# A change to a kernel

A Trainium2 kernel in raw Bass. Each change is traced through the code before it is run; then its result is given, and at the end why.

## The inputs

From the reference program:

~~~python
D_MODEL = 1024
BATCH = 1
SEQ = 512
DEPTH = 1
DEC_BATCH = 8
DEC_SEQ = 4
PAST_LEN = 2048
PAGE_SIZE = 128
D_MIX = D_MODEL
D_HGRN = D_MIX // 2
H_HGRN = 4
DK_HGRN = D_HGRN // H_HGRN
DV_HGRN = D_HGRN // H_HGRN
D_FOX = D_MIX - D_HGRN
H_FOX = 8
DH_FOX = D_FOX // H_FOX
D_FF = 2816
CHUNK_HGRN = 64
Q_BLOCK = 128
EPS = 1e-6
TINY = 1e-30
NEG = -1e30
D_IN = 4 * D_HGRN + 3 * D_FOX + H_FOX
kernel_name = 'hymba_hgrn2_fox_macaron_step'
_drawn_inputs = setup_inputs
def setup_inputs(seed: int = 0) -> dict:
    key = jax.random.key(seed)
    ks = jax.random.split(key, 24)
    n_pages = PAST_LEN // PAGE_SIZE
    n_used = DEC_BATCH * n_pages
    n_pool = n_used + max(1, n_used // 4)
    nrm = jax.random.normal
    f32 = jnp.float32
    page_table = jax.random.permutation(ks[0], n_pool)[:n_used].reshape(DEC_BATCH, n_pages).astype(jnp.int32)
    return {
        'x_prompt': nrm(ks[1], (BATCH, SEQ, D_MODEL), f32),
        'x_sample': nrm(ks[2], (DEC_BATCH, DEC_SEQ, D_MODEL), f32),
        'cache_k': nrm(ks[3], (DEPTH, n_pool, PAGE_SIZE, H_FOX, DH_FOX), f32),
        'cache_v': nrm(ks[4], (DEPTH, n_pool, PAGE_SIZE, H_FOX, DH_FOX), f32),
        'cache_logf': jax.nn.log_sigmoid(3.0 + nrm(ks[5], (DEPTH, n_pool, PAGE_SIZE, H_FOX), f32)),
        'state_hgrn': 0.5 * nrm(ks[6], (DEPTH, DEC_BATCH, H_HGRN, DK_HGRN, DV_HGRN), f32),
        'page_table': page_table,
        'norm_ffn1': 1.0 + 0.02 * nrm(ks[7], (DEPTH, D_MODEL), f32),
        'ffn1_w_in': nrm(ks[8], (DEPTH, D_MODEL, 2 * D_FF), f32) * D_MODEL ** -0.5,
        'ffn1_w_out': nrm(ks[9], (DEPTH, D_FF, D_MODEL), f32) * D_FF ** -0.5,
        'norm_mix': 1.0 + 0.02 * nrm(ks[10], (DEPTH, D_MODEL), f32),
        'w_in_mix': nrm(ks[11], (DEPTH, D_MODEL, D_IN), f32) * D_MODEL ** -0.5,
        'hgrn_lb': nrm(ks[12], (DEPTH, D_HGRN), f32),
        'fox_f_bias': 3.0 + 0.5 * nrm(ks[13], (DEPTH, H_FOX), f32),
        'hgrn_out_gain': 1.0 + 0.02 * nrm(ks[14], (DEPTH, D_HGRN), f32),
        'fox_out_gain': 1.0 + 0.02 * nrm(ks[15], (DEPTH, D_FOX), f32),
        'w_out_mix': nrm(ks[16], (DEPTH, D_MIX, D_MODEL), f32) * D_MIX ** -0.5,
        'norm_ffn2': 1.0 + 0.02 * nrm(ks[17], (DEPTH, D_MODEL), f32),
        'ffn2_w_in': nrm(ks[18], (DEPTH, D_MODEL, 2 * D_FF), f32) * D_MODEL ** -0.5,
        'ffn2_w_out': nrm(ks[19], (DEPTH, D_FF, D_MODEL), f32) * D_FF ** -0.5,
        'norm_final': 1.0 + 0.02 * nrm(ks[20], (D_MODEL,), f32),
    }
def setup_inputs(seed=0):
    import zlib
    import numpy as np
    out = dict(_drawn_inputs(seed))
    spreads = {}
    factors = {'norm_ffn1': 4.959,
     'hgrn_out_gain': 8.0,
     'fox_out_gain': 5.144,
     'norm_ffn2': 8.0,
     'norm_final': 2.963}
    for name, (base, spread) in spreads.items():
        noise = np.random.default_rng([zlib.crc32(name.encode()), seed]).standard_normal(out[name].shape)
        drawn = base * np.exp(spread * noise) if base else spread * noise
        out[name] = __import__('jax').numpy.asarray(drawn.astype(out[name].dtype))
    for name, factor in factors.items():
        out[name] = (out[name] * factor).astype(out[name].dtype)
    return out
~~~

## The kernel

This version passes the check below. Parts that the changes do not touch are left out, as marked.

~~~python
from contextlib import ExitStack
import numpy as np
import concourse.bass as bass
from concourse import mybir
F32 = mybir.dt.float32
F32R = mybir.dt.float32r
I32 = mybir.dt.int32
U8 = mybir.dt.uint8
ACT = mybir.ActivationFunctionType
ALU = mybir.AluOpType
AX_X = mybir.AxisListType.X
ds = bass.ds
P = 128
# ... lines 14 to 17 left out
SEQ = 512
DB, DS_ = 8, 4
NS = DB * DS_
T = SEQ + NS
HALF = T // 2
TT = SEQ // P
D_FF = 2816
KD = D // P
KF = D_FF // P
CHUNKS = (12, 10)
H_HG, H_FX, DH = 4, 8, 64
D_HG = D_FX = 512
D_IN = 4 * D_HG + 3 * D_FX + H_FX
MIX_TILES = (4 * D_HG + 3 * D_FX) // P
PAGES, PAGE, N_POOL = 16, 128, 160
PAST = PAGES * PAGE
UC = 2 * P
SLOT = max(CHUNKS) * UC
SCALE = DH ** -0.5
assert sum(CHUNKS) == KF and all(c % 2 == 0 for c in CHUNKS) and SEQ % P == 0
def build(nc, io):
    y_prompt, y_sample, k_prompt, v_prompt, lf_prompt, s_prompt, k_sample, v_sample, lf_sample, s_sample = io["outs"]
    ctx = ExitStack()
    with ctx:
        ROW = 4 * T
# ... lines 43 to 48 left out
        def at(name, shape, dt, offset):
            size = int(np.prod(shape[1:])) * (1 if dt == U8 else 4)
            assert offset + size <= END, (name, offset + size, END)
            return nc.alloc_sbuf_tensor_at(name, shape, dt, offset=offset)
        top = [C0]
        def const(name, shape, dt=F32):
            t = at(name, shape, dt, top[0])
            top[0] += (int(np.prod(shape[1:])) * (1 if dt == U8 else 4) + 31) // 32 * 32
            return t
# ... lines 58 to 66 left out
        pT = at("mix_projT", [P, MIX_TILES, T], F32, Z0 + 2 * KD * ROW)
# ... lines 68 to 83 left out
        RSTD_AT = top[0]
# ... lines 85 to 89 left out
        MS_AT = top[0]
# ... lines 91 to 93 left out
        root = sq
        y_warm = at("act_warm_out", [P, 1], F32, MS_AT)
        ident = const("ident", [P, P])
# ... lines 97 to 102 left out
        ps = ctx.enter_context(nc.psum_tensor("ps", [P, 8, 512], F32))
# ... lines 104 to 157 left out
        Y_ROWS = [slice(0, P)] * TT + [slice(P - NS, P)]
# ... lines 159 to 166 left out
        T_G, T_F, T_I, T_Q, T_FQ, T_FK, T_FV = (4 * n for n in range(7))
# ... lines 168 to 210 left out
        def mix_prologue(dve):
# ... lines 212 to 228 left out
            nc.vector.tensor_tensor(lb[:, :], hg_lb[:, :], hg_lb[:, :], ALU.subtract).then_inc(lb_step, 1)
# ... lines 230 to 234 left out
            nc.vector.tensor_tensor(lb[:, :], lb[:, :], lb[:, :], ALU.subtract).then_inc(lb_step, 1)
            dve.wait_ge(lb_step, 5)
            nc.vector.tensor_scalar(one_lb[:, :], lb[:, :], -1.0, 1.0, ALU.mult, ALU.add).then_inc(lb_step, 1)
        def make_mix_consts(pool):
# ... lines 239 to 270 left out
            nc.gpsimd.affine_select(two_heads[:, :].rearrange("p (a c) -> p a c", c=DH), two_heads[:, :].rearrange(
                "p (a c) -> p a c", c=DH), pattern=[[DH, 2], [0, DH]], compare_op=ALU.is_ge, fill=0.0, base=DH - 1,
# ... lines 273 to 278 left out
        class Steps:
            def __init__(self, name, steps):
                self.sem, self.steps = sem(name), steps.split()
            def after(self, step, turn=0):
                return turn * len(self.steps) + (self.steps.index(step) + 1)
        SETS, SET_PAGES = 4, 4
        HP = PAGE // 2
        K_RING, V_RING = 3, 6
        HEAD_AT = [2 + 9 * i for i in range(H_HG)]
        FOX_AT = 43
        UNIT_TILES = ((0, 1), (2,), (3,))
# ... lines 290 to 296 stand in the diff
        def unit_at(u):
            return FOX_AT + u + u // 6
        def value_turn(b, half, k):
            if b == DB - 1:
                return 8 * b + (9 if half == 0 else 11) + k // 2
            return 8 * b + (9 if half == 0 else 13) + k
# ... lines 303 to 321 left out
        M_AT = [RING + n * 4 * SLOT for n in range(6)]
        G_AT = [a + 4 * KD * UC for a in M_AT]
        class Area:
            def __init__(self, start, size):
                self.top, self.end = start, start + size
            def take(self, name, shape, dt=F32):
                t = at(name, shape, dt, self.top)
                self.top += (int(np.prod(shape[1:])) * 4 + 31) // 32 * 32
                assert self.top <= self.end, (name, self.top - self.end)
                return t
        def row(n):
            return Z0 + n * ROW
# ... lines 334 to 336 left out
        area = Area(M_AT[4], 4 * KD * UC)
        d_sfx = [area.take(f"d_suffix{n}", [P, 4 * PAGE]) for n in range(2)]
        d_p = area.take("d_prob", [P, 4 * PAGE])
        tmp = area.take("mix_tmp", [P, SEQ])
        area = Area(M_AT[5], 4 * KD * UC)
        d_pT = [area.take(f"d_probT{n}", [P, 2, 4, 2 * NR]) for n in range(2)]
        d_o = area.take("d_out", [P, D_FX])
        d_q = [area.take(f"d_queries{n}", [P, NJ * (NR + 2)]) for n in range(2)]
        d_pn = area.take("d_prob_new", [NR, NS])
        d_pTn = [area.take("d_probT_new0", [3 * NS, P], F32R), const("d_probT_new1", [3 * NS, P], F32R)]
        fx_z, fx_t, fx_lf = (at(f"forget_{n}", [H_FX, T], F32, a)
                             for n, a in (("z", RSTD_AT), ("t", MS_AT), ("log", SUMSQ_AT)))
        fx_cum = ffT
        lf_nat = const("lf_nat", [P, TT + 1, H_FX])
        area = Area(row(0), 8 * ROW)
        h_K = [area.take(f"h_k{n}", [P, SEQ]) for n in range(2)]
        h_Q = [area.take(f"h_q{n}", [P, SEQ]) for n in range(2)]
        h_T = area.take("h_totals", [P, SEQ])
        h_v = area.take("h_values", [P, TT, P])
        h_sc = [area.take(f"h_scores{n}", [P, SEQ]) for n in range(2)]
        h_ss, h_ms, h_r, h_t = (area.take(f"h_norm_{n}", [P, TT]) for n in ("sum", "mean", "root", "step"))
        s_F = area.take("s_f", [P, H_HG * NS])
        h_near = const("h_near_scores", [P, TT, NS])
        h_kn = at("h_k_nat", [P, TT, P], F32, RSTD_AT)
        h_S = at("h_states", [P, TT, P], F32, MS_AT)
        area = Area(row(8), 4 * ROW)
        s_S0 = area.take("s_states", [P, H_HG, DB // 2, P])
        s_o = area.take("s_out", [P, P])
        area = Area(row(12), 4 * ROW)
        s_vw = [area.take(f"s_v_wide{n}", [3 * NS, DB // 2, P], F32R) for n in range(2)]
        s_v = area.take("s_v_nat", [3 * NS, H_HG * P], F32R)
        s_kn = area.take("s_k_nat", [3 * NS, H_HG * P], F32R)
        s_y = area.take("s_y", [P, P])
        LATER_AT = top[0]
        d_later = const("d_later_pages", [P, P])
        s_K = at("s_k", [P, H_HG * NS], F32, LATER_AT)
        s_Q = const("s_q", [P, H_HG * NS])
        s_T2, s_T4 = const("s_totals2", [P, H_HG * NS // 2]), const("s_totals4", [P, H_HG * NS // 4])
        s_sc = const("s_scores", [2 * NS, H_HG * NS])
        s_ss, s_ms, s_r, s_t = (const(f"s_norm_{n}", [P, 1]) for n in ("sum", "mean", "root", "step"))
# ... lines 377 to 384 stand in the diff
        prob = [area.take(f"prob{j}", [P, SEQ]) for j in range(2)]
        probT = [area.take(f"probT{j}", [P, SEQ]) for j in range(2)]
        fx_nmax, fx_sum = (area.take(f"fx_{n}", [P, 2, TT]) for n in ("neg_max", "sum"))
        fx_inv = area.take("fx_inv", [P, TT])
        fn_ss, fn_ms, fn_r, fn_t = (area.take(f"fx_norm_{n}", [P, TT, 2]) for n in ("sum", "mean", "root", "step"))
        oF = pT
        fs_q, fs_m, fs_r = (at(f"sample_norm_{n}", [P, NJ, NS], F32, row(2 * KD + T_I) + 4 * P * n) for n in range(3))
# ... lines 392 to 395 left out
        HIGHS, NEW = slice(0, 3 * NS), slice(2 * NR, 3 * NR)
# ... lines 397 to 417 left out
        h_pe = Steps("hg_pe", "vt kt state out yt")
        h_act = Steps("hg_act", "near0 near1 near2 near3 v kn sq0 sq1 sq2 sq3 ln root y0 y1 y2 y3")
        hS_step, hn_v, hfin = sem("hg_state_step"), sem("hg_norm_v"), sem("hg_final")
        S_stored, Sn_stored = sem("S_stored"), sem("Sn_stored")
# ... lines 422 to 430 left out
        aug_const = sem("aug_const")
        q_staged, k_staged = sem("q_staged"), sem("k_staged_s")
        head_rows = sem("head_rows")
        mask_wide = sem("mask_wide")
        fs_done, fs_max, fs_exp = (sem(n) for n in ("fs_done", "fs_max", "fs_exp"))
# ... lines 436 to 469 left out
        def later_pages_tensor(pe):
            pe.wait_ge(lf_scan, H_FX + 1)
            pe.wait_ge(mix_consts, 1)
            pe.matmul(LATER, d_later[:, :], d_tot[:, :], start=True, stop=True, skip_group_check=True).then_inc(tot_done, 1)
# ... lines 474 to 476 left out
        def suffix_vector(dve):
            dve.wait_ge(lf_scan, H_FX + 2)
            nc.vector.tensor_tensor(d_inc[:, :, :], d_tot[:, :].rearrange("p (h o) -> p h o", o=1)
                                    .to_broadcast([P, H_FX, PAGE]), d_inc[:, :, :], ALU.subtract).then_inc(suf_ready, 1)
# ... lines 481 to 578 left out
        def mix_stores_waited(sp):
# ... lines 580 to 583 left out
            sp.wait_ge(S_stored, 16 * H_HG)
# ... lines 585 to 603 left out
        def levels_tensor(pe, x):
            def blocks(lhs, rhs, level):
                reach = 2 ** max(level - NEAR, 0)
                for c in range(TT):
                    for g in range(4):
# ... lines 609 to 614 left out
                        mm = pe.matmul(ps[g * NS:(g + 1) * NS, B_L, out], lhs[:, k], rhs[:, q], start=True, stop=True,
                                       skip_group_check=True)
# ... lines 617 to 630 left out
        def heads_tensor(pe, x):
            for i in range(H_HG):
                n = x - HEAD_AT[i]
                if n == 6:
# ... lines 635 to 638 left out
                    mm.then_inc(h_pe.sem, 1)
                if n == 7:
# ... lines 641 to 644 left out
                    mm.then_inc(h_pe.sem, 1)
                if n == 8:
                    pe.wait_ge(h_act.sem, h_act.after("kn", i))
                    for c in range(TT):
                        mm = pe.matmul(ps[:, B_C, c * P:(c + 1) * P], h_kn[:, c, :], h_v[:, c, :], start=True, stop=True,
                                       skip_group_check=True)
                    mm.then_inc(h_pe.sem, 1)
                if n == 10:
# ... lines 653 to 655 left out
                    for c in range(TT):
                        o = ps[:, B_C, c * P:(c + 1) * P]
                        mm = pe.matmul(o, h_sc[i % 2][:, c * P:(c + 1) * P], h_v[:, c, :], start=True, stop=(c == 0),
                                       skip_group_check=True)
                        if c:
                            mm = pe.matmul(o, h_Q[i % 2][:, c * P:(c + 1) * P], h_S[:, c - 1, :], start=False, stop=True,
                                           skip_group_check=True)
                    mm.then_inc(h_pe.sem, 1)
                if n == 13:
# ... lines 665 to 667 left out
                    mm.then_inc(h_pe.sem, 1)
        def states_tensor(pe, x):
            def went(step):
                return s_pe.sem, 1
            def cross(hb, step, free):
                pe.wait_ge(s_dve.sem, s_dve.after(free))
                pe.wait_ge(S0_landed[hb], 16 * H_HG)
                for h in range(H_HG):
                    mm = pe.matmul(ps[h * NS:(h + 1) * NS, B_D, :], s_Q[:, h * NS:(h + 1) * NS],
                                   s_S0[:, h, :, :].rearrange("k b v -> k (b v)"), start=True, stop=True,
                                   skip_group_check=True)
                mm.then_inc(*went(step))
# ... lines 680 to 683 left out
            if x == 1:
                pe.wait_ge(s_act.sem, s_act.after("v"))
                pe.wait_ge(s_dve.sem, s_dve.after("q"))
                for h in range(H_HG):
                    s = slice(h * NS, (h + 1) * NS)
                    pe.matmul(ps[0:NS, B_D, h * NS:(h + 1) * NS], s_K[:, s], pT[:, T_Q + h, SEQ:T], start=True, stop=True,
                              skip_group_check=True)
                    mm = pe.matmul(ps[0:NS, B_D, P + h * NS:P + (h + 1) * NS], s_K[:, s], s_Q[:, s], start=True, stop=True,
                                   skip_group_check=True)
                mm.then_inc(*went("lv0"))
            if x == 3:
                pe.wait_ge(s_dve.sem, s_dve.after("t2"))
                for h in range(H_HG):
                    s = slice(h * NS, (h + 1) * NS)
                    mm = pe.matmul(ps[0:NS, B_D, h * NS:(h + 1) * NS], s_K[:, s], s_Q[:, s], start=True, stop=True,
                                   skip_group_check=True)
# ... lines 700 to 713 left out
            for hb in range(2):
                h = x - STATE_AT[hb]
                if 0 <= h < H_HG:
# ... lines 717 to 723 left out
                    pe.matmul(ps[:, B_D, :], s_kn[:, h * P:(h + 1) * P],
                              s_vw[h % 2][:, :, :].rearrange("t b v -> t (b v)"), start=True, stop=True,
                              skip_group_check=True).then_inc(*went(f"st{hb}{h}"))
            if x == 13:
                pe.wait_ge(s_dve.sem, s_dve.after("S03"))
                pe.wait_ge(s_act.sem, s_act.after("sc"))
                for h in range(H_HG):
                    mm = pe.matmul(ps[h * NS:(h + 1) * NS, B_D, 0:P], s_sc[:, h * NS:(h + 1) * NS],
                                   s_v[0:2 * NS, h * P:(h + 1) * P].bitcast(F32), start=True, stop=True,
                                   skip_group_check=True)
# ... lines 734 to 736 left out
            if x == 29:
                pe.wait_ge(s_act.sem, s_act.after("y"))
                pe.wait_ge(s_dve.sem, s_dve.after("S13"))
                pe.transpose(ps[:, B_D, 0:P], s_y[:, :], ident[:, :]).then_inc(*went("y"))
            c = x - KV_AT
            if 0 <= c < 2 * TT + 1:
                if c:
                    pe.wait_ge(kv_copied, c)
                else:
                    pe.wait_ge(s_dve.sem, s_dve.after("gain"))
                src, i = (T_FK, c) if c < TT + 1 else (T_FV, c - TT - 1)
                n = N_TOK[i]
# ... lines 749 to 754 stand in the diff
                    continue
# ... lines 756 to 772 stand in the diff
                h, r = divmod(u, 3)
                tiles = UNIT_TILES[r]
                if x == unit_at(u) + 3:
                    pe.wait_ge(fpt_copied, u + 1)
                    if r == 0:
                        if h:
# ... lines 779 to 782 left out
                    for t in tiles:
                        for s in range(t + 1):
                            for g in range(4):
                                rows = slice(g * NS, (g + 1) * NS)
                                mm = pe.matmul(ps[rows, B_C, t * DH:(t + 1) * DH],
                                               probT[u % 2][:, k * P + g * NS:k * P + (g + 1) * NS],
                                               v_nat[:, s, h * DH:(h + 1) * DH], start=(s == 0), stop=(s == t),
                                               skip_group_check=True)
# ... lines 791 to 840 left out
        def rows_tensor(pe, x):
            b, i = divmod(x, 8)
            if x == 3:
                pe.wait_ge(dc_step, 1)
                pe.wait_ge(fx_step, 6)
                pe.matmul(ps[:, B_M, M_CUM:M_CUM + NS], d_e8[:, :], fx_cum[:, SEQ:T], start=True, stop=True,
                          skip_group_check=True)
# ... lines 848 to 905 left out
        def products_tensor(pe, x):
            def scores(y, k):
# ... lines 908 to 910 left out
                for q in range(2):
                    g = 2 * half + q
                    c0 = (k * SET_PAGES + 2 * q) * HP
                    keys = d_kT[:, y % 2, :, c0:c0 + 2 * HP].rearrange("p r (m c) -> p m r c", c=HP)
                    mm = pe.matmul(ps[g * NR:(g + 1) * NR, B_S, pp * 2 * PAGE:(pp + 1) * 2 * PAGE],
                                   d_q[b % 2][:, j * NR:(j + 1) * NR], keys, start=(j == 0), stop=(j == NJ - 1),
                                   skip_group_check=True)
                mm.then_inc(qk_done, 1)
            def values(w, b, half, k):
# ... lines 920 to 925 left out
                for q in range(2):
                    g = 2 * (1 - half) + q
                    out = ps[g * NR:(g + 1) * NR, B_O, :]
                    pe.matmul(out, d_pT[b % 2][:, half, k, q * NR:(q + 1) * NR], src[:, q, :], start=(k == 0),
                              stop=(k == 3), skip_group_check=True).then_inc(pv_done, 1)
# ... lines 931 to 984 left out
        def heads_scalar(act, x):
            for i in range(H_HG):
                n = x - HEAD_AT[i]
                if n == 7:
                    act.wait_ge(h_pe.sem, h_pe.after("vt", i))
                    if i:
                        act.wait_ge(h_pe.sem, h_pe.after("out", i - 1))
                    nc.scalar.activation(h_v[:, :, :].rearrange("p c v -> p (c v)"), ps[:, B_C, :], ACT.Copy)\
                        .then_inc(h_act.sem, 1)
                if n == 8:
                    act.wait_ge(h_pe.sem, h_pe.after("kt", i))
                    if i:
                        act.wait_ge(h_pe.sem, h_pe.after("yt", i - 1))
                    nc.scalar.activation(h_kn[:, :, :].rearrange("p c v -> p (c v)"), ps[:, B_C, :], ACT.Copy)\
                        .then_inc(h_act.sem, 1)
                if n == 11:
                    act.wait_ge(h_pe.sem, h_pe.after("out", i))
                    for c in range(TT):
                        nc.scalar.activation(h_kn[:, c, :], ps[:, B_C, c * P:(c + 1) * P], ACT.Square,
                                             accum_out=h_ss[:, c:c + 1]).then_inc(h_act.sem, 1)
                if n == 12:
                    act.wait_ge(hn_v, 4 * i + 1)
                    nc.scalar.activation(h_r[:, :], h_ms[:, :], ACT.Ln).then_inc(h_act.sem, 1)
                    act.wait_ge(h_act.sem, h_act.after("ln", i))
                    nc.scalar.activation(h_r[:, :], h_r[:, :], ACT.Exp, scale=-0.5).then_inc(h_act.sem, 1)
                if n == 13:
                    act.wait_ge(hn_v, 4 * i + 4)
                    for c in range(TT):
                        nc.scalar.activation(h_kn[:, c, :], ps[:, B_C, c * P:(c + 1) * P], ACT.Copy,
                                             scale=h_r[:, c:c + 1]).then_inc(h_act.sem, 1)
        def states_scalar(act, x):
# ... lines 1016 to 1041 left out
            if x == 22:
                act.wait_ge(s_dve.sem, s_dve.after("sum"))
# ... lines 1044 to 1053 left out
            if 0 <= c < 2 * TT + 1:
# ... lines 1055 to 1062 left out
                nc.scalar.activation(dst, ps[0:n, B_D, :], ACT.Copy).then_inc(kv_copied, 1)
        def near_scalar(act, x):
            for i in range(H_HG):
                n = x - HEAD_AT[i]
                if n == NEAR:
                    act.wait_ge(hp_done, 8 * i + NEAR + 1)
                    for g in range(4):
                        rows = slice(g * NS, (g + 1) * NS)
                        nc.scalar.activation(h_sc[i % 2][rows, :].rearrange("p (c q) -> p c q", c=TT)[:, :, rows],
                                             h_near[rows, :, :], ACT.Copy).then_inc(h_act.sem, 1)
        def wide_scalar(act, x):
            def wide(hb, h):
# ... lines 1075 to 1078 left out
                for b in range(DB // 2):
                    one = nc.scalar.activation(s_vw[h % 2][:, b, :], s_v[:, h * P:(h + 1) * P].bitcast(F32), ACT.Copy,
                                               scale=bmask4[0:3 * NS, hb * 4 + b:hb * 4 + b + 1])
                one.then_inc(s_act.sem, 1)
            for hb in range(2):
# ... lines 1084 to 1088 left out
                    wide(hb, 0)
                    wide(hb, 1)
                if n == 3:
                    wide(hb, 2)
                if n == 4:
# ... lines 1094 to 1107 stand in the diff
                    n = sum(t + 1 for t in UNIT_TILES[u % 3]) * P
                    act.wait_ge(fpt_done, u + 1)
                    if u >= 2:
                        act.wait_ge(fpv_done, u - 1)
                    nc.scalar.activation(probT[u % 2][:, 0:n], ps[:, B_D, 0:n], ACT.Copy).then_inc(fpt_copied, 1)
            for j in range(NJ):
                if x == NORM_AT[j] + 7:
                    act.wait_ge(fn_T, j + 1)
                    nc.scalar.activation(o_hi[:, H_HG + j, 0:SEQ], ps[:, B_D, :], ACT.Copy, scale=fx_gain[:, j:j + 1])\
                        .then_inc(fn_hi, 1)
        def fox_exp_scalar(act, x):
            for u in range(UNITS):
                if x == unit_at(u) + 1:
                    h, r = divmod(u, 3)
                    c0 = 0
# ... lines 1123 to 1132 left out
        def fox_scalar(act, x):
            for j in range(NJ):
# ... lines 1135 to 1145 left out
                if n == 2:
# ... lines 1147 to 1149 left out
                    nc.scalar.activation(fn_r[:, :, :], fn_r[:, :, :], ACT.Exp, scale=-0.5).then_inc(fn_a, 1)
        def keys_scalar(act, x):
            if x < 2 * DB * SETS:
                act.wait_ge(kT_done, 2 * x + 2)
                for k in range(2 if x < KEYS_BY_SCALAR else 1):
                    if x >= 2:
                        act.wait_ge(qk_done, 2 * (x - 1))
                    nc.scalar.activation(d_kT[:, x % 2, k, :], ps[:, B_KT + k, :], ACT.Copy).then_inc(kc_act, 1)
        def decode_scalar(act, x):
            b, i = divmod(x, 8)
            def query(b):
# ... lines 1161 to 1163 left out
                for p in range(2):
                    half = slice(p * DH, (p + 1) * DH)
                    dst = d_q[b % 2][half, :].rearrange("k (j c) -> k j c", j=NJ)[:, :, p:p + NR:H_FX]
                    nc.scalar.activation(dst, pT[half, T_FQ:T_FQ + NJ, SEQ + b * DS_:SEQ + (b + 1) * DS_], ACT.Copy,
                                         scale=SCALE).then_inc(dq_done, 1)
# ... lines 1169 to 1179 left out
            def copy_probsT(b, half):
# ... lines 1181 to 1183 left out
                nc.scalar.activation(d_pT[b % 2][:, half, :, :].rearrange("s p r -> s (p r)"),
                                     ps[:, B_M, M_PT:M_PT + 8 * NR], ACT.Copy).then_inc(pt_copied[half], 1)
# ... lines 1186 to 1188 left out
            def copy_out(b, half):
# ... lines 1190 to 1193 left out
                nc.scalar.activation(d_o[rows, :], ps[rows, B_O, :], ACT.Copy).then_inc(oc_done[half], 1)
# ... lines 1195 to 1211 left out
            if i == 4 and 1 <= b <= DB:
                act.wait_ge(dd_step, b)
                nc.scalar.activation(d_sm[:, 3:4], d_sm[:, 2:3], ACT.Exp, scale=-1.0).then_inc(de_done, 1)
# ... lines 1215 to 1221 left out
        def mix_scalar(act, split_hi):
            act.preload_act_table_set("natural_log_exp_and_others")
            for x in range(TURNS):
# ... lines 1225 to 1238 left out
                if 43 <= x < 47:
# ... lines 1240 to 1243 left out
                    nc.scalar.activation(o_hi[:, i, :], pT[:, T_G + i, :], ACT.Copy).then_inc(hh_hi, 1)
# ... lines 1245 to 1255 left out
                if x == 71:
# ... lines 1257 to 1259 left out
                    nc.scalar.activation(fs_r[:, :, :], fs_r[:, :, :], ACT.Exp, scale=-0.5).then_inc(fs_a, 1)
                if x == 72:
                    act.wait_ge(fs_v, 7)
                    nc.scalar.activation(o_hi[:, H_HG:KD, SEQ:T], oF[:, T_FV:T_FV + NJ, SEQ:T], ACT.Copy).then_inc(fn_hi, 1)
# ... lines 1264 to 1267 left out
        def forget_vector(dve, x):
            if x == 2:
                dve.wait_ge(fx_step, 4)
                nc.vector.scalar_tensor_tensor(fx_lf[:, :], fx_z[:, :], 0.0, fx_t[:, :], ALU.min,
                                               ALU.subtract).then_inc(fx_step, 1)
# ... lines 1273 to 1308 left out
        def levels_vector(dve, x):
# ... lines 1310 to 1316 left out
            for i in range(H_HG):
# ... lines 1318 to 1326 left out
                elif 0 <= n < NL:
# ... lines 1328 to 1344 left out
                    elif n == NEAR:
                        far(i, slice(0, NS), slice(NS, 2 * NS))
                        far(i, slice(2 * NS, 3 * NS), slice(3 * NS, P)).then_inc(hp_done, 1)
                    else:
                        far(i, slice(0, P // 2), slice(P // 2, P)).then_inc(hp_done, 1)
# ... lines 1350 to 1353 left out
        def head_query_vector(dve, i):
            nc.vector.tensor_tensor(h_Q[i % 2][:, :], mix_tile(T_Q, i, cols=slice(0, SEQ)),
                                    mix_tile(T_F, i, cols=slice(0, SEQ)), ALU.mult).then_inc(hq_upd, 1)
        def heads_vector(dve, x):
            for i in range(H_HG):
# ... lines 1359 to 1362 left out
                if n == 9:
                    dve.wait_ge(h_pe.sem, h_pe.after("state", i))
                    dve.wait_ge(hT_upd, NL * i + NL)
                    if i:
                        dve.wait_ge(S_stored, 16 * i)
# ... lines 1368 to 1375 left out
                if n == 11:
                    dve.wait_ge(h_act.sem, h_act.after("sq3", i))
                    nc.vector.tensor_scalar(h_ms[:, :], h_ss[:, :], 1.0 / P, EPS, ALU.mult, ALU.add).then_inc(hn_v, 1)
                if n == 12:
                    dve.wait_ge(h_act.sem, h_act.after("root", i))
                    nc.vector.tensor_tensor(h_t[:, :], h_r[:, :], h_r[:, :], ALU.mult).then_inc(hn_v, 1)
# ... lines 1382 to 1387 left out
                if n == 14:
                    dve.wait_ge(h_pe.sem, h_pe.after("yt", i))
# ... lines 1390 to 1403 left out
        def states_vector(dve, x):
            def own(step):
                dve.wait_ge(s_dve.sem, s_dve.after(step))
# ... lines 1407 to 1421 left out
            def masked(hb):
                nc.vector.tensor_tensor(tmp[:, :].rearrange("p (b v) -> p b v", v=P),
                                        ps[:, B_D, :].rearrange("p (b v) -> p b v", v=P),
                                        bmask4[:, hb * 4:hb * 4 + 4].rearrange("p (b o) -> p b o", o=1)
                                        .to_broadcast([P, DB // 2, P]), ALU.mult).then_inc(s_dve.sem, 1)
# ... lines 1427 to 1480 left out
            if x == 28:
                dve.wait_ge(s_act.sem, s_act.after("root"))
# ... lines 1483 to 1489 left out
            if x == 30:
                went("gain", "y")
                three = s_F[:, :].rearrange("p (h t) -> p h t", h=H_HG)
                nc.vector.tensor_tensor(three, ps[:, B_D, 0:P].rearrange("p (h t) -> p h t", h=H_HG),
                                        hg_gain[:, :].rearrange("p (h o) -> p h o", o=1).to_broadcast([P, H_HG, NS]),
                                        ALU.mult).then_inc(s_dve.sem, 1)
                own("gain")
# ... lines 1497 to 1511 stand in the diff
                    h, r = divmod(u, 3)
                    c0 = 0
                    for t in UNIT_TILES[r]:
                        c1 = c0 + (t + 1) * P
                        dve.wait_ge(fs_done, TT * h + UNIT_TILES[r][-1] + 1)
                        if u == 0:
                            dve.wait_ge(mask_wide, 2)
                        nc.vector.tensor_tensor_reduce(ps[:, B_L, c0:c1], ps[:, B_L, c0:c1], fx_mask[:, SEQ - (c1 - c0):SEQ], -1.0,
                                                       -NEG, ALU.add, ALU.min, fx_nmax[:, h % 2, t:t + 1]).then_inc(fs_max, 1)
                        c0 = c1
        def fox_vector(dve, x):
            for h in range(H_FX):
                if x == unit_at(3 * h + 2) + 4:
# ... lines 1525 to 1528 left out
                    nc.vector.tensor_tensor(o_nat[:, :, h * DH:(h + 1) * DH],
                                            ps[:, B_C, 0:TT * DH].rearrange("p (t d) -> p t d", d=DH),
                                            fx_inv[:, :].rearrange("p (t o) -> p t o", o=1).to_broadcast([P, TT, DH]),
                                            ALU.mult).then_inc(fo_scaled, 1)
            for j in range(NJ):
                n = x - NORM_AT[j]
                if n == 1:
                    dve.wait_ge(fn_sq, j + 1)
                    nc.vector.tensor_reduce(fn_ss[:, :, :].rearrange("p t a -> p (t a)"),
                                            norm_squares(j).rearrange("p (a d) -> p a d", d=DH), AX_X, ALU.add).then_inc(fn_v, 1)
# ... lines 1539 to 1652 left out
        def mix_vector(dve, split_lo):
# ... lines 1654 to 1658 left out
            for x in range(TURNS):
# ... lines 1660 to 1693 left out
                if x == 71:
                    dve.wait_ge(oF_done, 2 * DB)
                    dve.wait_ge(fs_done, 4 * (H_FX - 1))
# ... lines 1697 to 1701 left out
            nc.vector.tensor_scalar(flat_m, ps[:, B_L, 0:NJ * NS], 1.0 / DH, EPS, ALU.mult, ALU.add).then_inc(fs_v, 1)
# ... lines 1703 to 1715 left out
            dve.wait_ge(fn_hi, NJ - 1)
            nc.vector.tensor_tensor(o_lo[:, H_HG:KD, SEQ:T], o, o_hi[:, H_HG:KD, SEQ:T].bitcast(F32), ALU.subtract)\
                .then_inc(fn_lo, 1)
            fox_vector(dve, LAST_NORM + 1)
            fox_lo_vector(dve, LAST_NORM)
# ... lines 1721 to 1738 stand in the diff
                nc.gpsimd.tensor_scalar(near[:, 4:5], near[:, 0:1], near[:, 1:2], near[:, 2:3], op, op).then_inc(done, 1)
                pool.wait_ge(done, 10 * b - 5)
                nc.gpsimd.tensor_scalar(near[:, 5:6], near[:, 4:5], near[:, 3:4], None, op).then_inc(done, 1)
                pool.wait_ge(done, 10 * b - 4)
                for g in range(4):
# ... lines 1744 to 1757 left out
        def mix_gpsimd(pool):
            pool.wait_ge(ff_done, 1)
            for n in range(2):
                nc.gpsimd.memset(d_q[n][:, :], 0.0).then_inc(d_zero, 1)
                nc.gpsimd.tensor_scalar(d_pTn[n][:, :], ident[HIGHS, :], 0.0, None, ALU.mult).then_inc(d_zero, 1)
# ... lines 1763 to 1765 left out
            for x in range(TURNS):
                groups_gpsimd(pool, x)
                for hb in range(2):
                    if x == STATE_AT[hb] + 6:
                        for h in range(H_HG):
                            states_out(pool, hb, h)
# ... lines 1772 to 1801 stand in the diff
                src = (io["x_prompt"][0, X_ROW[i]:X_ROW[i + 1], :] if X_ROW[i] < SEQ else
                       io["x_sample"].rearrange("b t d -> (b t) d"))
                sp.dma_start(x_nat[0:X_N[i], i, :], src).then_inc(x_landed[i], 16)
            for i in range(3):
                load_x(i)
            def small_loads():
# ... lines 1808 to 1876 left out
        def _(pe):
# ... lines 1878 to 1883 left out
            def transpose_x(i):
# ... lines 1885 to 1894 left out
                if i == 0:
                    pe.wait_ge(gain_rows_landed, 16 * 4)
                    pe.transpose(ps[:, 0, 0:4 * KD], gain_rows[:, :], ident[0:4 * KD, 0:4 * KD]).then_inc(xt_done, 1)
# ... lines 1898 to 2049 left out
            for i in range(TT + 1):
                mm = pe.matmul(ps[:, 7, i:i + 1], sumsq[:, Y_COLS[i]], ones[:, 0:1], start=True, stop=True,
                               skip_group_check=True)
# ... lines 2053 to 2064 left out
        def _(act):
# ... lines 2066 to 2088 left out
            def ffn(f, p0, stage):
                q0 = f * KF
                for c, (kt, pairs) in enumerate(zip(CHUNKS, (IN_A, IN_B))):
# ... lines 2092 to 2107 left out
                    for i in range(KD // 4):
                        for j in range(2):
# ... lines 2110 to 2117 left out
                            if end:
# ... lines 2119 to 2122 left out
                                for d in two:
                                    if d < KD - 1:
                                        nc.scalar.activation(x_gained[:, d, :], xT[:, d, :], ACT.Copy,
                                                             scale=gains[:, 3, d:d + 1]).then_inc(xg_ready, 1)
                    p0 += KD // 4
            def next_input(stage, d0):
                f = 0 if stage < 2 else 1
                for d in range(d0, d0 + 2):
                    act.wait_ge(x_ready, KD * (stage - 1) + d + 1)
                    nc.scalar.activation(n_hi[f][:, d, :], xT[:, d, :], ACT.Copy,
                                         scale=gains[:, stage, d:d + 1]).then_inc(nhi_ready, 1)
# ... lines 2134 to 2201 left out
            for i in range(TT + 1):
                act.wait_ge(yt_done[0], i + 1)
                nc.scalar.activation(y_nat[Y_ROWS[i], i, 0:512], ps[Y_ROWS[i], 2 * (i % TT), :], ACT.Copy,
                                     scale=y_rstd[Y_ROWS[i], i:i + 1]).then_inc(y_copied[0], 1)
# ... lines 2206 to 2428 left out
~~~

## The check

Each version is built for the chip and then run in the instruction-level simulator with its race detector on. The run must end, and the outputs must be finite and agree with the reference within bounds. A version can fail by a data race, a semaphore race, a deadlock, NaN or inf, wrong values, a read of memory that it has not written, or a refusal by the build. The simulator fills memory that was never written with NaN and refuses most reads of bytes that still belong to an earlier tile.

## Change 1, to the kernel above

~~~diff
--- before.py
+++ after.py
@@ -290,7 +290,7 @@
         UNITS = H_FX * len(UNIT_TILES)
         TURNS = 73
         KEYS_BY_SCALAR = 36
-        AUG_Q, AUG_K, AUG = slice(64, 64 + H_FX), slice(96, 96 + H_FX), 96 + H_FX
+        CUM_HI, CUM_LO = slice(64, 64 + H_FX), slice(96, 96 + H_FX)
         B_KT, B_S, B_O, B_M, B_L, B_C, B_D = 0, 2, 3, 4, 5, 6, 7
         M_NEW, M_CUM, M_LF, M_PT, M_PTN, M_OUT = 0, 0, 64, 0, 256, 0
         NR = DS_ * H_FX
@@ -377,8 +377,11 @@
         v_nat = at("v_nat", [P, TT, D_FX], F32, row(8))
         k_st = [at(f"k_staged{n}", [P, D_FX], F32, row(12) + n * 4 * D_FX) for n in range(4)]
         area = Area(row(2 * KD + T_I), 4 * ROW)
-        q_aug = [area.take(f"q_aug{j}", [AUG, SEQ]) for j in range(2)]
-        k_aug = [area.take(f"k_aug{j}", [AUG, SEQ]) for j in range(2)]
+        q_one = [area.take(f"q_hi_hi{j}", [P, SEQ], F32R) for j in range(2)]
+        k_one = [area.take(f"k_hi_lo{j}", [P, SEQ], F32R) for j in range(2)]
+        q_two = [at(f"q_lo_pick{j}", [P, SEQ], F32R, (row(7), RSTD_AT)[j]) for j in range(2)]
+        k_two = [at(f"k_hi_cum{j}", [P, SEQ], F32R, (row(6), MS_AT)[j]) for j in range(2)]
+        cum_hi = at("cum_hi", [H_FX, SEQ], F32R, row(2 * KD + T_Q) + 12 * SEQ)
         area = Area(row(2 * KD + T_F), 4 * ROW)
         o_nat = area.take("o_nat", [P, TT, D_FX])
         area = Area(row(2 * KD + T_Q), 4 * ROW)
@@ -749,6 +752,10 @@
                 for q in range(4):
                     mm = pe.transpose(ps[0:n, B_D, q * P:(q + 1) * P], pT[:, src + q, i * P:i * P + n], ident[:, :])
                 mm.then_inc(kvt_done, 1)
+        def stage_turn(h):
+            return (FOX_AT - 2, FOX_AT)[h] if h < 2 else unit_at(3 * (h - 2) + 2) + 1
+        def rows_through(h):
+            return 3 * (h + 1) + (h + 1) // 2
         def fox_scores_tensor(pe, x):
             for u in range(UNITS):
                 if x != unit_at(u):
@@ -756,17 +763,21 @@
                 h, r = divmod(u, 3)
                 j = h % 2
                 if r == 0:
-                    pe.wait_ge(q_staged, h + 1)
-                    pe.wait_ge(k_staged, h + 1)
-                    pe.wait_ge(head_rows, 2 * h + 2)
+                    if h < 2:
+                        pe.wait_ge(aug_const, 4 * h + 5)
+                    pe.wait_ge(q_staged, 2 * h + 2)
+                    pe.wait_ge(k_staged, 3 * h + 3)
+                    pe.wait_ge(head_rows, rows_through(h))
                 if u:
                     pe.wait_ge(fs_exp, TT * h + UNIT_TILES[r][0])
                 else:
                     pe.wait_ge(hp_done, 8 * H_HG)
                 c0 = 0
                 for t in UNIT_TILES[r]:
-                    pe.matmul(ps[:, B_L, c0:c0 + (t + 1) * P], q_aug[j][:, t * P:(t + 1) * P], k_aug[j][:, 0:(t + 1) * P],
-                              start=True, stop=True, skip_group_check=True).then_inc(fs_done, 1)
+                    out, q, k = ps[:, B_L, c0:c0 + (t + 1) * P], slice(t * P, (t + 1) * P), slice(0, (t + 1) * P)
+                    pe.matmul(out, q_one[j][:, q], k_one[j][:, k], start=True, stop=False, skip_group_check=True)
+                    pe.matmul(out, q_two[j][:, q], k_two[j][:, k], start=False, stop=True, skip_group_check=True)\
+                        .then_inc(fs_done, 1)
                     c0 += (t + 1) * P
         def fox_values_tensor(pe, x):
             for u in range(UNITS):
@@ -1094,14 +1105,15 @@
                     wide(hb, 3)
         def fox_stage_scalar(act, x):
             for h in range(H_FX):
-                if x == (FOX_AT - 2 if h < 2 else unit_at(3 * (h - 2) + 2) + 1):
+                if x == stage_turn(h):
                     j = h % 2
                     if h < 2:
-                        act.wait_ge(aug_const, 8)
+                        act.wait_ge(h_pe.sem, h_pe.after("vt", H_HG - 1))
                     else:
                         act.wait_ge(fs_done, 4 * (h - 1))
-                    nc.scalar.activation(q_aug[j][0:DH, :], pT[j * DH:(j + 1) * DH, T_FQ + h // 2, 0:SEQ], ACT.Copy,
-                                         scale=SCALE).then_inc(q_staged, 1)
+                    for half in range(2):
+                        nc.scalar.activation(q_one[j][half * DH:(half + 1) * DH, :], pT[j * DH:(j + 1) * DH, T_FQ + h // 2, 0:SEQ],
+                                             ACT.Copy, scale=SCALE).then_inc(q_staged, 1)
         def fox_copy_scalar(act, x):
             for u in range(UNITS):
                 if x == unit_at(u) + 3:
@@ -1497,15 +1509,28 @@
                 g = pT[:, T_G:T_G + H_HG, SEQ:T]
                 nc.vector.tensor_tensor(g, g, three, ALU.mult).then_inc(s_dve.sem, 1)
         def fox_stage_vector(dve, x):
+            for j in range(2):
+                if x == stage_turn(j) + 1:
+                    dve.wait_ge(aug_const, 4 * j + 4)
+                    nc.vector.scalar_tensor_tensor(k_two[j][CUM_LO, :], fx_cum[:, 0:SEQ], -1.0, cum_hi[:, :].bitcast(F32), ALU.mult,
+                                                   ALU.subtract).then_inc(aug_const, 1)
             for h in range(H_FX):
-                if x == (FOX_AT - 2 if h < 2 else unit_at(3 * (h - 2) + 2) + 1):
-                    j = h % 2
+                j = h % 2
+                half, other = slice(j * DH, (j + 1) * DH), slice(DH, P)
+                k = pT[half, T_FK + h // 2, 0:SEQ]
+                if x == stage_turn(h):
                     if h < 2:
-                        dve.wait_ge(aug_const, 8)
+                        dve.wait_ge(h_pe.sem, h_pe.after("vt", H_HG - 1))
                     else:
                         dve.wait_ge(fs_done, 4 * (h - 1))
-                    nc.vector.tensor_copy(k_aug[j][0:DH, :], pT[j * DH:(j + 1) * DH, T_FK + h // 2, 0:SEQ])\
+                    nc.vector.tensor_copy(k_one[j][half, :], k).then_inc(k_staged, 1)
+                    dve.wait_ge(k_staged, 3 * h + 1)
+                    nc.vector.tensor_tensor(k_one[j][other, :], k, k_one[j][half, :].bitcast(F32), ALU.subtract)\
                         .then_inc(k_staged, 1)
+                if x == stage_turn(h) + 1:
+                    dve.wait_ge(q_staged, 2 * h + 2)
+                    nc.vector.scalar_tensor_tensor(q_two[j][0:DH, :], pT[half, T_FQ + h // 2, 0:SEQ], SCALE,
+                                                   q_one[j][half, :].bitcast(F32), ALU.mult, ALU.subtract).then_inc(k_staged, 1)
         def fox_max_vector(dve, x):
             for u in range(UNITS):
                 if x == unit_at(u) + 1:
@@ -1721,18 +1746,19 @@
             fox_vector(dve, LAST_NORM + 3)
             fox_lo_vector(dve, LAST_NORM + 7)
         def head_turn(h):
-            return FOX_AT - 4 if h < 2 else unit_at(3 * (h - 2) + 2) + 1
+            return stage_turn(h)
         def groups_gpsimd(pool, x):
             b, i = divmod(x, 8)
             def combine(col, n, op, done):
                 near, over = d_gather[n], d_all[n]
-                if x > FOX_AT - 5:
-                    pool.wait_ge(aug_const, 8)
+                for j in range(2):
+                    if x > stage_turn(j):
+                        pool.wait_ge(aug_const, 4 * j + 4)
                 if x > FOX_AT - 3:
                     pool.wait_ge(mask_wide, 2)
                 heads = sum(x > head_turn(h) for h in range(H_FX))
                 if heads:
-                    pool.wait_ge(head_rows, 2 * heads)
+                    pool.wait_ge(head_rows, rows_through(heads - 1))
                 for g in range(4):
                     nc.gpsimd.tensor_copy(near[:, g:g + 1], col[g * NR:(g + 1) * NR, :]).then_inc(done, 1)
                 pool.wait_ge(done, 10 * b - 6)
@@ -1772,30 +1798,43 @@
                 if x == STATE_AT[0] + 8:
                     pool.wait_ge(Sn_stored, 16 * H_HG)
                     states_in(pool, 1)
-                if x == FOX_AT - 5:
-                    pool.wait_ge(h_pe.sem, h_pe.after("vt", H_HG - 1))
-                    for j in range(2):
-                        nc.gpsimd.memset(q_aug[j][:, :], 0.0).then_inc(aug_const, 1)
-                        nc.gpsimd.memset(k_aug[j][:, :], 0.0).then_inc(aug_const, 1)
-                    pool.wait_ge(aug_const, 4)
-                    for j in range(2):
-                        nc.gpsimd.tensor_copy(q_aug[j][AUG_Q, :], fx_cum[:, 0:SEQ]).then_inc(aug_const, 1)
-                        nc.gpsimd.tensor_scalar(k_aug[j][AUG_K, :], fx_cum[:, 0:SEQ], -1.0, None, ALU.mult)\
-                            .then_inc(aug_const, 1)
+                for j in range(2):
+                    if x == stage_turn(j):
+                        zero = ident[DH:P, 0:1].to_broadcast([DH, SEQ])
+                        pool.wait_ge(mask_wide, 2)
+                        if j == 0:
+                            pool.wait_ge(h_pe.sem, h_pe.after("out", H_HG - 1))
+                            nc.gpsimd.tensor_scalar(cum_hi[:, :], fx_cum[:, 0:SEQ], -1.0, None, ALU.mult).then_inc(aug_const, 1)
+                        else:
+                            pool.wait_ge(h_pe.sem, h_pe.after("yt", H_HG - 1))
+                            pool.wait_ge(S_stored, 16 * H_HG)
+                            pool.wait_ge(aug_const, 5)
+                        nc.gpsimd.tensor_scalar(k_two[j][DH:P, :], zero, 0.0, None, ALU.mult).then_inc(aug_const, 1)
+                        nc.gpsimd.tensor_scalar(q_two[j][DH:P, :], zero, 0.0, None, ALU.mult).then_inc(aug_const, 1)
+                        pool.wait_ge(aug_const, 4 * j + 3)
+                        nc.gpsimd.tensor_copy(k_two[j][CUM_HI, :], cum_hi[:, :].bitcast(F32)).then_inc(aug_const, 1)
+                        pool.wait_ge(aug_const, 4 * j + 4)
                 if x == FOX_AT - 3:
                     pool.wait_ge(hp_done, 8 * H_HG)
                     pool.wait_ge(s_dve.sem, s_dve.after("lv1"))
-                    pool.wait_ge(head_rows, 4)
                     nc.gpsimd.memset(fx_mask[:, 0:SEQ - P], 0.0).then_inc(mask_wide, 1)
                     nc.gpsimd.tensor_copy(fx_mask[:, SEQ - P:SEQ], neg_mask[:, :]).then_inc(mask_wide, 1)
+                    pool.wait_ge(mask_wide, 2)
                 for h in range(H_FX):
-                    if x == (FOX_AT - 4 if h < 2 else unit_at(3 * (h - 2) + 2) + 1):
+                    if x == head_turn(h):
+                        j = h % 2
+                        half = slice(j * DH, (j + 1) * DH)
                         if h >= 2:
                             pool.wait_ge(fs_done, 4 * (h - 1))
                             pool.wait_ge(mask_wide, 2)
+                            pool.wait_ge(head_rows, rows_through(h - 1))
                         picked = ident[0:H_FX, h:h + 1].to_broadcast([H_FX, SEQ])
-                        nc.gpsimd.tensor_copy(k_aug[h % 2][AUG_Q, :], picked).then_inc(head_rows, 1)
-                        nc.gpsimd.tensor_copy(q_aug[h % 2][AUG_K, :], picked).then_inc(head_rows, 1)
+                        nc.gpsimd.tensor_copy(q_two[j][CUM_HI, :], picked).then_inc(head_rows, 1)
+                        nc.gpsimd.tensor_copy(q_two[j][CUM_LO, :], picked).then_inc(head_rows, 1)
+                        pool.wait_ge(head_rows, rows_through(h - 1) + 2)
+                        for out in (k_two, k_one)[:j + 1]:
+                            nc.gpsimd.tensor_copy(out[j][0:DH, :], pT[half, T_FK + h // 2, 0:SEQ]).then_inc(head_rows, 1)
+                        pool.wait_ge(head_rows, rows_through(h))
         @block.sync
         def _(sp):
             def load_x(i):
~~~

### Trace

1. The diff in order.
- Constants: `AUG_Q, AUG_K, AUG` become `CUM_HI` = 64:72 and `CUM_LO` = 96:104.
- Buffers: `q_one`, `k_one` take the T_I area. `q_two[0]` sits at `row(7)`, `k_two[0]` at `row(6)`, `q_two[1]` at RSTD_AT, `k_two[1]` at MS_AT, and `cum_hi` in T_Q at byte 6144.
- `stage_turn`, `rows_through` are new.
- PE scores: two F32R matmuls into B_L per tile; new wait targets on `aug_const`, `q_staged`, `k_staged`, `head_rows`.
- Scalar stage: `q_one` in two halves, with a wait on "vt".
- Vector stage: cum low part, `k_one` high and low, `q_two` low.
- Pool: `head_turn` equals `stage_turn`, `combine` waits change, and zero fills, cum rows, picked rows and key copies are rewritten. The `head_rows` wait before the mask goes away.

2. Arithmetic. For j = 0, `half` = 0:64 and `other` = 64:128, so `k_one` holds high and low keys against two copies of high q. For j = 1, `half` and `other` are both 64:128. Is the high part lost? The low part overwrites it in place, while Pool writes rounded keys to `k_one[1][0:DH]` through `(k_two, k_one)[:j + 1]`. All 128 rows are filled. `q_two` times `k_two` adds q_low·k_high and, through the picked rows, -cum high and low of the key. The former +cum of the query is gone; it is constant along a score row, so softmax cancels it. This closes.

3. Operands. Both Vector SBUF inputs start at the same partition in each staging op: 0 and 0, or 64 and 64. `CUM_LO` reads two tensors starting at 0 and writes at 96. Pool touches SBUF only. Each matmul output is at most 384 or 512 columns within B_L, one bank; `start=True, stop=False` then `start=False, stop=True` is one ordinary group.

4. Counts. `aug_const`, j = 0: cum_hi 1, zero fills 2 and 3, wait 3, copy 4, wait 4, Vector 5. For j = 1: wait 5, fills 6 and 7, wait 4+3 = 7, copy 8, Vector waits 8 and makes 9. PE waits 5 and 9. `head_rows`: `rows_through` gives 0, 3, 7, 10, 14 for h = -1, 0, 1, 2, 3, matching 3 increments for even h and 4 for odd. `k_staged`: 1 and 2 at turn 41, 3 at turn 42; h = 1 waits for 4 after its first write at turn 43, then 5 and 6. `q_staged`: 2 per head. At the late end, h = 7 asks `k_staged` 24, `q_staged` 16 and `head_rows` 28, all reached. No cycle appears: Pool's wait for 5 at turn 43 needs Vector turn 42, which needs Pool turn 41 and Scalar turn 41.

5. `cum_hi` at T_Q + 6144. prob0, prob1, probT0, probT1 begin at 0, 2048, 4096, 6144, so it shares `probT[1]`. Last read: Vector at turn 44. First `probT[1]` write: Scalar at `unit_at(1) + 3` = 47, after transposes that need unit 1's maxima, which Vector issues at turn 45. ScalarE and VectorE queues are strict FIFO per the Trainium skill's PSUM page, so this chain follows the turn-44 op. Closed on the printed chain.

6. `q_two[1]` and `k_two[1]` cover `h_kn` and `h_S`. Pool waits for "yt" of head 3 and `S_stored` 64 before its fills; "yt" transposes what the y copies left in `h_kn`. Vector's write to `q_two[1]` at turn 44 comes after its `CUM_LO` wait for `aug_const` 8. Closed.

7. `k_two[0]` and `q_two[0]` in rows 6 and 7. T = 544, ROW = 2176. The area from `row(0)` lays out: h_K 0–4096, h_Q to 8192, h_T to 10240, h_v to 12288, h_sc0 to 14336, h_sc1 to 16384, then `h_ss, h_ms, h_r, h_t` at 32 bytes each to 16512, and s_F (512 bytes) to 17024. `k_two[0]` is 13056–15104: only h_sc. `q_two[0]` is 7·2176 = 15232 to 17280: h_sc1, all four norm tiles, and s_F.

8. Does the wait before the fill cover those? Pool for j = 0 waits `h_pe.after("out", H_HG - 1)` and `mask_wide` 2. "out" ends the reads of h_sc1. The norm tiles are used after it. Head 3 has HEAD_AT = 29: at turn 40 Scalar, after "out", writes `accum_out=h_ss[:, c:c + 1]` and Vector writes `h_ms`; at turn 41 Scalar writes `h_r` by Ln and Exp and Vector computes `h_t`; at turn 42 Scalar reads `scale=h_r[:, c:c + 1]` on all 128 partitions.

9. Pool at turn 41 runs `tensor_scalar(q_two[0][DH:P, :], zero, ...)` over all 512 columns, so bytes 16384–16512 of partitions 64–127 are overwritten. Could another wait order it after the four y copies? `mask_wide` is Pool's own, from turn 40, behind `hp_done` and `lv1`. `combine` waits on `aug_const`, `mask_wide`, `head_rows` and its own counts in print; its remaining waits are left out, and nothing printed gives Pool at turn 41 the completion of Scalar's turn 42. The j = 1 branch has the "yt" wait that would imply it, but runs two turns later.

10. A second writer has the same gap. Vector at turn 42 writes `q_two[0][0:DH, :]` after `q_staged` 2, which Scalar raises at turn 41. Scalar's y copies at turn 42 read `h_r[0:64]` after `hn_v` 16; they signal `h_act`, and this Vector write does not wait for that. So `h_r` in partitions 0–63 is also open to a concurrent write.

11. In the old code q_aug and k_aug lay only in T_I, so `h_norm_*` had no such overlap; the bytes are newly shared. The accidental result could be zeros in `h_r` and wrong head-3 outputs, but the unordered write and read are met first by the race detector. Other counts and lifetimes checked hold. The forecast is a data race between Pool's turn-41 fill of `q_two[0]` and head 3's norm tiles, with Vector's turn-42 write as a second instance.

Verdict before the run: it fails with a data race (chance of passing: 6 in 100).

### Result

The version read memory that it had not written, or went out of bounds.

~~~text
RuntimeError: Attempt to read data for sbuf tensor h_norm_root_159 (id: 115) accessed memory that's potentially conflicting with
  - q_lo_pick0_191 (line 52, 
~~~

## Trying a fix

Steps 8 to 10 found this fault. `h_norm_root` is `h_r`, the tile head 3's turn-42 copies read as scale; `q_lo_pick0` is `q_two[0]` at `row(7)`. The message, cut after line 52, is a refused read. Moving the four norm tiles clears both writers without new waits.

~~~diff
--- before.py
+++ after.py
@@ -355,5 +355,6 @@
         h_v = area.take("h_values", [P, TT, P])
         h_sc = [area.take(f"h_scores{n}", [P, SEQ]) for n in range(2)]
-        h_ss, h_ms, h_r, h_t = (area.take(f"h_norm_{n}", [P, TT]) for n in ("sum", "mean", "root", "step"))
+        h_ss, h_ms, h_r, h_t = (at(f"h_norm_{n}", [P, TT], F32, row(8) - 32 * (4 - i))
+                                for i, n in enumerate(("sum", "mean", "root", "step")))
         s_F = area.take("s_f", [P, H_HG * NS])
         h_near = const("h_near_scores", [P, TT, NS])
~~~

`q_two[0]` ends at byte 17280 and `v_nat` starts at 17408, so four 32-byte slots fit exactly between them. `s_F` slides to 16384–16896; its printed last use, on Vector at turn 30, precedes the fill. No count or wait changes, so no deadlock is added. The remaining risks are a left-out tile in those 128 bytes, or a second fault that the refused read hid. Chance of passing: 73 in 100.

The patched version passed the check.

The run confirms that the move clears the refusal and bears out that nothing behind it fails the check; the patched version was not run on a chip. It cures the fault: both writers of `q_two[0]` lose the shared norm bytes, with no wait added and the change kept whole. `s_F`, now at 16384 to 16896, still lies under `q_two[0]` and depends on Pool's earlier waits.

## Why change 1 failed

The deciding rule comes from the check's description: most reads of bytes that another tile has taken are refused. Before the change nothing printed was placed over these norm tiles while they were in use. Pool's new wait for "out" stops short of head 3's norm chain, and no printed wait puts Vector's turn-42 write after the copies that read `h_r`. A chip could be harmed too: the Trainium skill's architecture page calls unsynchronised access to the same memory by independent engines a real hazard, and a replaced `h_r` scales head 3 wrongly.

The trace in hindsight. Steps 7 to 10 reach the cause and their byte sums hold. Step 11 went wrong: "the unordered write and read are met first by the race detector". Which checker speaks first was assumed. The printed waits let Pool's fill or Vector's turn-42 write land after `h_r` is last written and before the copies have read it, and a read that follows such a write is one that the simulator refuses. The message names the two tiles but, as printed, neither the reading nor the writing instruction, so it does not tell which of the two writers took the bytes.

Step 7 lists `s_F` and never closes it. Its printed last use is at turn 30, on Vector, before head 3's last `hp_done`, which Pool awaits ahead of `mask_wide`. Step 5 checks `cum_hi` against its successor `probT[1]` only. It also covers parts of heads 2 and 3 of T_Q; the "out" wait for head 3 follows the matmuls that read `h_Q`, made from those queries.

To carry over. When a change places a new tile over a scratch area, list every tile in the covered bytes, small ones included, and check that each engine's writes to the new tile are ordered, by a wait or a chain of waits, after the last use of each old one. Where such a write can land before an old tile's last read, expect the stale-tile refusal as well as a race report.
